# A change to a kernel

A Trainium2 kernel in Tile. Each change is traced through the code before it is run; then its result is given, and at the end why.

## The inputs

From the reference program:

~~~python
D_MODEL = 1024
BATCH = 1
SEQ = 1024
DEPTH = 2
N_MIXERS = 2
N_META = 16
EXPAND = 2
E_POOL = EXPAND * D_MODEL
POOL_WINDOWS = (2, 4, 8, 16)
N_POOL_GROUPS = len(POOL_WINDOWS)
POOL_GROUP_DIM = E_POOL // N_POOL_GROUPS
E_HGRN = EXPAND * D_MODEL
HGRN_HEAD_DIM = 128
N_HGRN_HEADS = E_HGRN // HGRN_HEAD_DIM
CHUNK = 64
PAD_FRONT = (-N_META) % CHUNK
N_POOL_LAYERS = (DEPTH + 1) // 2
N_HGRN_LAYERS = DEPTH // 2
EPS = 1e-6
kernel_name = "hybrid_pool_hgrn2_meta"
_drawn_inputs = setup_inputs
def setup_inputs(seed: int = 0) -> dict:
    key = jax.random.key(seed)
    ks = jax.random.split(key, 12)
    nrm = jax.random.normal
    f32 = jnp.float32
    return {
        "x": nrm(ks[0], (BATCH, SEQ, D_MODEL), f32),
        "meta_tokens": nrm(ks[1], (N_META, D_MODEL), f32),
        "norm_w": 1.0 + 0.05 * nrm(ks[2], (DEPTH, D_MODEL), f32),
        "pool_w_in": nrm(ks[3], (N_POOL_LAYERS, D_MODEL, 2 * E_POOL), f32) * D_MODEL ** -0.5,
        "pool_w_grp": nrm(ks[4], (N_POOL_LAYERS, N_POOL_GROUPS, POOL_GROUP_DIM, POOL_GROUP_DIM), f32) * POOL_GROUP_DIM ** -0.5,
        "pool_scale": 1.0 + 0.1 * nrm(ks[5], (N_POOL_LAYERS, E_POOL), f32),
        "pool_w_out": nrm(ks[6], (N_POOL_LAYERS, E_POOL, D_MODEL), f32) * E_POOL ** -0.5,
        "hgrn_w_in": nrm(ks[7], (N_HGRN_LAYERS, D_MODEL, 4 * E_HGRN), f32) * D_MODEL ** -0.5,
        "hgrn_lb_logits": 1.0 + 0.5 * nrm(ks[8], (DEPTH, E_HGRN), f32),
        "hgrn_o_norm": 1.0 + 0.05 * nrm(ks[9], (N_HGRN_LAYERS, E_HGRN), f32),
        "hgrn_w_out": nrm(ks[10], (N_HGRN_LAYERS, E_HGRN, D_MODEL), f32) * E_HGRN ** -0.5,
        "final_norm_w": 1.0 + 0.05 * nrm(ks[11], (D_MODEL,), f32),
    }
def setup_inputs(seed=0):
    import zlib
    import numpy as np
    out = dict(_drawn_inputs(seed))
    spreads = {}
    factors = {}
    for name, (base, spread) in spreads.items():
        noise = np.random.default_rng([zlib.crc32(name.encode()), seed]).standard_normal(out[name].shape)
        drawn = base * np.exp(spread * noise) if base else spread * noise
        out[name] = __import__('jax').numpy.asarray(drawn.astype(out[name].dtype))
    for name, factor in factors.items():
        out[name] = (out[name] * factor).astype(out[name].dtype)
    return out
~~~

## The kernel

This version passes the check below. Parts that the changes do not touch are left out, as marked.

~~~python
from contextlib import ExitStack
import concourse.bass as bass
import concourse.tile as tile
from concourse import mybir
from concourse.masks import make_identity
from concourse._compat import with_exitstack
F32 = mybir.dt.float32
F32R = mybir.dt.float32r
U8 = mybir.dt.uint8
AF = mybir.ActivationFunctionType
ALU = mybir.AluOpType
P = 128
D = 1024
KD = D // P
META = 16
SEQ = 1024
L = META + SEQ
NT = SEQ // P
E = 2048
ME = E // P
WINDOWS = (2, 4, 8, 16)
HEADS = 16
EPS = 1e-6
CH = 260
PT = 2 * CH
TP = (
# ... lines 27 to 29 left out
TT = [(0, META)] + [(META + i * P, P) for i in range(NT)]
PRODUCTS = ("P1", "P2", "P6", "P5", "P7", "P3", "P4")
OPENS = ("P1", "P2", "P5")
BANK_A = ("P1", "P6", "P7", "P4")
PIECES = {
# ... lines 35 to 37 left out
LOOK = 3
LB_MIN = -3.4
@with_exitstack
def kernel_body(
    ctx: ExitStack,
    tc: tile.TileContext,
    x: bass.AP,
    meta_tokens: bass.AP,
    norm_w: bass.AP,
    pool_w_in: bass.AP,
# ... lines 48 to 50 left out
    hgrn_w_in: bass.AP,
    hgrn_lb_logits: bass.AP,
    hgrn_o_norm: bass.AP,
    hgrn_w_out: bass.AP,
    final_norm_w: bass.AP,
    out: bass.AP,
):
    nc = tc.nc
    vec, act, pool, pe = nc.vector, nc.scalar, nc.gpsimd, nc.tensor
    mul, add, sub = ALU.mult, ALU.add, ALU.subtract
    cst = ctx.enter_context(tc.tile_pool(name="cst", bufs=1))
    wp = ctx.enter_context(tc.tile_pool(name="wp", bufs=1))
    ps_mm = ctx.enter_context(tc.tile_pool(name="ps_mm", bufs=3, space=bass.MemoryType.PSUM))
    ps_at = ctx.enter_context(tc.tile_pool(name="ps_at", bufs=2, space=bass.MemoryType.PSUM))
    dr = ctx.enter_context(tc.tile_pool(name="dr", bufs=1, space=bass.MemoryType.DRAM))
    x = x.rearrange("b l d -> (b l) d")
    outf = out.rearrange("b l d -> (b l) d")
    h_dram = dr.tile([SEQ, D], F32, tag="h", name="h_dram")
    u_dram = dr.tile([ME, P, L], F32, tag="u", name="u_dram")
    s_dram = dr.tile([ME, P, L], F32, tag="s", name="s_dram")
    g_dram = dr.tile([HEADS, P, L], F32, tag="g", name="g_dram")
    a_dram = dr.tile([HEADS, P, SEQ], F32, tag="a", name="a_dram")
    def mmbanks():
        return ps_mm.tile([P, 2, 512], F32, tag="mm", name="mm")
    def atbank():
        return ps_at.tile([P, 512], F32, tag="at", name="at")
    ident = cst.tile([P, P], F32, tag="ident", name="ident")
    make_identity(nc, ident)
    nhalf = cst.tile([P, 16], F32, tag="nhalf", name="nhalf")
    pool.memset(nhalf, -0.5)
    invc = cst.tile([P, 16], F32, tag="invc", name="invc")
    for i in range(15):
        pool.memset(invc[:, i : i + 1], 1.0 / (i + 1))
    m32 = cst.tile([P, 512], U8, tag="m32", name="m32")
    def rstd_into(r, ssq, tn, n, dim):
        vec.tensor_scalar(r[:tn, :n], ssq[:tn, :n], 1.0 / dim, EPS, mul, add)
        pool.tensor_tensor(r[:tn, :n], r[:tn, :n], nhalf[:tn, :n], ALU.pow)
    def small(name, bufs=4):
        return cst.tile([P, 16], F32, tag=name, name=name, bufs=bufs)
    def rawtile():
        return wp.tile([P, 1024], F32, tag="raw", name="raw", bufs=3)
    vr = [rawtile()[:48, :P], rawtile()[:32, :P]]
    nc.sync.dma_start(vr[0][0:32], hgrn_lb_logits.rearrange("a (k p) -> (a k) p", p=P))
    nc.sync.dma_start(vr[0][32:48], norm_w.rearrange("a (k p) -> (a k) p", p=P))
    nc.sync.dma_start(vr[1][0:16], pool_scale.rearrange("a (k p) -> (a k) p", p=P))
    nc.sync.dma_start(vr[1][16:32], hgrn_o_norm.rearrange("a (k p) -> (a k) p", p=P))
    vecs = cst.tile([P, 80], F32, tag="vecs", name="vecs")
    nw = [vecs[:, 32:40], vecs[:, 40:48]]
    pscale = vecs[:, 48:64]
    onorm = vecs[:, 64:80]
    for v, o in ((vr[0], 0), (vr[1], 48)):
        n = v.shape[0]
        b = atbank()
        pe.transpose(out=b[:, :n], in_=v, identity=ident[:n, :n])
        vec.tensor_copy(vecs[:, o : o + n], b[:, :n])
    lbd = cst.tile([P, 16], F32, tag="lbd", name="lbd")
    vec.tensor_tensor(lbd, vecs[:, 16:32], vecs[:, 0:16], sub)
    lm = small("lm", 1)
    vec.tensor_reduce(lm[:, 0:1], lbd, op=ALU.min, axis=mybir.AxisListType.X)
    fps = atbank()
    pe.transpose(out=fps[:1, :P], in_=lm[:, 0:1], identity=ident)
    vec.tensor_reduce(lm[0:1, 1:2], fps[:1, :P], op=ALU.min, axis=mybir.AxisListType.X)
    vec.tensor_scalar(lm[0:1, 2:3], lm[0:1, 1:2], LB_MIN, None, ALU.is_ge)
    flag = cst.tile([1, 1], mybir.dt.int32, tag="flag", name="flag")
    vec.tensor_copy(flag, lm[0:1, 2:3])
    lb = cst.tile([P, 16], F32, tag="lb", name="lb")
    oml = cst.tile([P, 16], F32, tag="oml", name="oml")
    act.activation(lb, lbd, AF.Sigmoid)
    vec.tensor_scalar(oml, lb, -1.0, 1.0, mul, add)
    def split(hi, lo, src):
        act.copy(hi, src)
        vec.tensor_tensor(lo, src, hi.bitcast(F32), sub)
    def by4(ap):
        return ap.rearrange("p (s c t) -> p s c t", s=2, c=2)
    def whole(fast):
        es = ExitStack()
        un = es.enter_context(tc.tile_pool(name="un", bufs=1))
        n_units = 38 if fast else 36
        gen = None if fast else es.enter_context(tc.tile_pool(name="gen", bufs=1))
        def unit(name, dtype=F32):
            return un.tile([P, L], dtype, tag="u", name=name, bufs=n_units)
        def half(name):
            return un.tile([P, 2, CH], F32, tag="h", name=name, bufs=8)
        now, due = [0], {}
        def later(k, fn):
            due.setdefault(now[0] + k, []).append(fn)
        raw_views, raws, feed, fed = [], {}, [], []
        def rawid(view):
            raw_views.append(view)
            return len(raw_views) - 1
        def ensure(i):
            for j in range(len(raws), min(i + 1, len(raw_views))):
                raws[j] = rawtile()
                if j < 2:
                    vec.tensor_copy(raws[j][:8, 0:1], stat[0][:8, 0:1])
                v = raw_views[j]
                nc.sync.dma_start(raws[j].rearrange("p (a b) -> p a b", b=v.shape[2]), v)
        limit, spare = [7], [2]
        def fill():
            while feed and len(fed) < LOOK and limit[0] > 0:
                fed.append(feed.pop(0)())
                limit[0] -= 1
        def need():
            if not fed:
                fed.append(feed.pop(0)())
                limit[0] -= 1
            return fed.pop(0)
        def tick():
            now[0] += 1
            for fn in due.pop(now[0] - 1, []):
                fn()
            fill()
        def wslot():
            if spare[0] > 0:
                spare[0] -= 1
                return unit("w", F32R)[:, :1024].rearrange("p (h k) -> p h k", h=2)
            return wp.tile([P, 2, 512], F32R, tag="w", name="w", bufs=5)
        def split_w(src):
            w = wslot()
            if len(src.shape) == 3:
                hi, lo = (w[:, i].rearrange("p (a b) -> p a b", b=src.shape[2]) for i in range(2))
            else:
                hi, lo = w[:, 0], w[:, 1]
            split(hi, lo, src)
            return w
        def pair(view1, view2):
            i1, i2 = rawid(view1), rawid(view2)
            st = {}
            def blocks():
                r1, r2 = raws[i1], raws[i2]
                return r1[:, :512], r1[:, 512:], r2[:, :512], r2[:, 512:]
            def p1():
                ensure(i2)
                return split_w(blocks()[0])
            def p2():
                return split_w(blocks()[1])
            def p6():
                a11, a12, a21, a22 = blocks()
                s1, s2 = (half(n).rearrange("p a b -> p (a b)")[:, :512] for n in ("S1", "S2"))
                st["s1"], st["s2"] = s1, s2
                vec.tensor_tensor(s1, a21, a22, add)
                vec.tensor_tensor(s2, s1, a11, sub)
                return split_w(s2)
            def p5():
                ensure(i2 + 1)
                return split_w(st["s1"])
            def p7():
                a11, a12, a21, a22 = blocks()
                vec.tensor_tensor(a21, a11, a21, sub)
                return split_w(a21)
            def p3():
                a11, a12, a21, a22 = blocks()
                vec.tensor_tensor(a12, a12, st["s2"], sub)
                return split_w(a12)
            def p4():
                ensure(i2 + 2)
                return split_w(blocks()[3])
            feed.extend((p1, p2, p6, p5, p7, p3, p4))
        T = {n: [None, None] for n in PRODUCTS}
        def make_T(p, hn):
            d = {}
            def put(name, srcs):
                hi, lo = (unit(f"T{s}", F32R).rearrange("p (k t) -> p k t", k=4) for s in "hl")
                for i, s in enumerate(srcs):
                    n = s.shape[1]
                    split(hi[:, i * n : (i + 1) * n], lo[:, i * n : (i + 1) * n], s)
                T[name][p] = (hi, lo)
            def B(k, c):
                return [hn[2 * k + i].rearrange("p k (c t) -> p k c t", c=2)[:, :, c] for i in range(2)]
            def diff(name, xs, ys):
                t = unit("T").rearrange("p (k t) -> p k t", k=4)
                for i in range(2):
                    vec.tensor_tensor(t[:, 2 * i : 2 * i + 2], xs[i], ys[i], sub)
                d[name] = t
            def halves(t):
                return [t[:, 0:2], t[:, 2:4]]
            def s1():
                put("P1", B(0, 0))
            def s2():
                put("P2", B(1, 0))
            def s3():
                diff("1", B(0, 1), B(0, 0))
                diff("2", B(1, 1), halves(d["1"]))
                put("P6", [d["2"]])
            def s4():
                put("P5", [d["1"]])
                diff("4", B(1, 0), halves(d["2"]))
            def s5():
                diff("3", B(1, 1), B(0, 1))
                put("P7", [d["3"]])
            def s6():
                put("P3", B(1, 1))
                put("P4", [d["4"]])
            return [s1, s2, s3, s4, s5, s6]
        stat = [None]
        def load_tokens(p, i):
            t0, tn = TP[p][i]
            ht = unit("ht")
            nc.sync.dma_start(ht[:tn, :D], meta_tokens if t0 == 0 else x[t0 - META : t0 - META + tn])
            return ht
        def tokens(p, w, ys=None, hts=None, lag=2):
            hn, held = [], {}
            def first(i):
                t0, tn = TP[p][i]
                o = t0 - p * PT
                ht, sq = hts.pop(0) if hts else load_tokens(p, i), unit("sq")
                ssq, r = small("ssq", 3), small("rstd", 4)
                if ys is not None:
                    for h in range(2):
                        b = atbank()
                        for k in range(4):
                            kk = h * 4 + k
                            pe.transpose(
                                out=b[:tn, k * P : (k + 1) * P], in_=ys[kk // 2][:, kk % 2, o : o + tn], identity=ident
                            )
                        hh = ht[:tn, h * 512 : h * 512 + 512]
                        vec.tensor_tensor(hh, hh, b[:tn], add)
                    if t0 > 0:
                        nc.sync.dma_start(h_dram[t0 - META : t0 - META + tn], ht[:tn, :D])
                act.activation(sq[:tn, :D], ht[:tn, :D], AF.Square, accum_out=ssq[:tn, 0:1])
                rstd_into(r, ssq, tn, 1, D)
                if i == 3:
                    stat[0] = r
                if ys is None:
                    vec.tensor_scalar(sq[:tn, :D], ht[:tn, :D], r[:tn, 0:1], None, mul)
                else:
                    act.activation(sq[:tn, :D], ht[:tn, :D], AF.Copy, scale=r[:tn, 0:1])
                held[i] = sq
            def second(i):
                if not hn:
                    hn.extend(unit("hn").rearrange("p (k t) -> p k t", k=2) for _ in range(4))
                t0, tn = TP[p][i]
                o = t0 - p * PT
                xt = held.pop(i)
                b = mmbanks().rearrange("p h (k t) -> p (h k) t", t=P)
                for k in range(KD):
                    pe.transpose(out=b[:, k, :tn], in_=xt[:tn, k * P : (k + 1) * P], identity=ident[:tn, :tn])
                for j in range(4):
                    ks = slice(2 * j, 2 * j + 2)
                    if j == 0 or (j == 2 and ys is not None):
                        for k in (2 * j, 2 * j + 1):
                            act.activation(hn[j][:, k % 2, o : o + tn], b[:, k, :tn], AF.Copy, scale=w[:, k : k + 1])
                    else:
                        ww = w[:, ks].unsqueeze(2).to_broadcast([P, 2, tn])
                        vec.tensor_tensor(hn[j][:, :, o : o + tn], b[:, ks, :tn], ww, mul)
            n = len(TP[p])
            steps = []
            for i in range(n + lag):
                def step(i=i):
                    if i < n:
                        first(i)
                    if i >= lag:
                        second(i - lag)
                steps.append(step)
            return steps + make_T(p, hn)
        def products(passes, m, m2, kept=None):
            s = slice(passes[0], passes[-1] + 1)
            a = x_ = None
            for i, name in enumerate(PRODUCTS):
                if kept is not None and len(kept) == 7:
                    w = kept[i]
                    if i >= 2:
                        limit[0] += 1
                else:
                    w = need()
                    if kept is not None:
                        kept.append(w)
                if name == "P1":
                    a = mmbanks()
                elif name == "P2":
                    x_ = mmbanks()
                b = a if name in BANK_A else x_
                for p in passes:
                    th, tl = T[name][p]
                    for k in range(4):
                        ks = slice(k * P, (k + 1) * P)
                        o = b[:, p, :CH]
                        first = name in OPENS and k == 0
                        kw = dict(skip_group_check=True)
                        pe.matmul(o, lhsT=w[:, 0, ks], rhs=th[:, k], start=first, stop=False, **kw)
                        pe.matmul(o, lhsT=w[:, 0, ks], rhs=tl[:, k], start=False, stop=False, **kw)
                        pe.matmul(o, lhsT=w[:, 1, ks], rhs=th[:, k], start=False, stop=k == 3, **kw)
                bs = b[:, s, :CH]
                if name in ("P1", "P6", "P5"):
                    t = half(name)
                    act.copy(t[:, s], bs)
                    if name == "P1":
                        p1 = t
                    elif name == "P6":
                        u2 = t
                    else:
                        p5 = t
                elif name == "P2":
                    m(s, 0, bs, p1[:, s])
                elif name == "P7":
                    m2(s, 1, bs, p5[:, s])
                elif name == "P3":
                    m(s, 1, bs, u2[:, s])
                else:
                    m2(s, 0, bs, None)
                tick()
        w_in0 = pool_w_in[0].rearrange("(k p) n -> p k n", p=P)
        def cols(w, t):
            return w[:, :, t * P : (t + 1) * P]
        def make_mask():
            mt = unit("mt")[:, :512]
            mv = mt.rearrange("p (c b i) -> p c b i", c=4, b=4)
            pool.memset(mt, 1.0)
            pool.affine_select(mv, mv, [[0, 4], [-32, 4], [0, 32]], ALU.is_ge, 0.0, base=0, channel_multiplier=1)
            pool.affine_select(mv, mv, [[0, 4], [32, 4], [1, 32]], ALU.is_ge, 0.0, base=0, channel_multiplier=-1)
            pool.tensor_copy(m32, mt)
# ... lines 362 to 365 left out
            def put_v(s, c, bs, other):
                vec.tensor_tensor(v4[:, s, c], other, bs, add)
                done[0] += s.stop - s.start
                if done[0] == 4:
                    later(1, lambda: pooled(t, v))
# ... lines 371 to 401 left out
        def group(p, g):
            us = []
            for k in range(4):
                ur = half("ur").rearrange("p a b -> p (a b)")
                nc.sync.dma_start(ur, u_dram[g * 4 + k][:, p * PT : (p + 1) * PT])
                u = unit("u", F32R).rearrange("p (h t) -> p h t", h=2)
                split(u[:, 0], u[:, 1], ur)
                us.append(u)
            ready_u[p, g] = us
# ... lines 411 to 429 left out
        def mm3(ps, w, xs, first, last):
            for k in range(4):
                ks = slice(k * P, (k + 1) * P)
                for c in range(2):
                    cs = slice(c * CH, (c + 1) * CH)
                    o = ps[:, c, :CH]
                    pe.matmul(o, lhsT=w[:, 0, ks], rhs=xs[k][:, 0, cs], start=first and k == 0, stop=False)
                    pe.matmul(o, lhsT=w[:, 0, ks], rhs=xs[k][:, 1, cs], start=False, stop=False)
                    pe.matmul(o, lhsT=w[:, 1, ks], rhs=xs[k][:, 0, cs], start=False, stop=last and k == 3)
        def out_stage(p, a):
            hs = []
            for m in range(KD):
                if m % 2 == 0:
                    hs.append(unit("h").rearrange("p (k t) -> p k t", k=2))
                if m == 5 and p == 0:
                    group(1, 0)
                if m == 5 and p == 1:
                    ahead.extend(load_tokens(1, i) for i in range(3))
                ps = mmbanks()
                for q in range(4):
                    mm3(ps, need(), [a[4 * q + i] for i in range(4)], q == 0, q == 3)
                    tick()
                act.copy(hs[-1][:, m % 2].rearrange("p (c t) -> p c t", c=2), ps[:, :, :CH])
            return hs
        def feed_grp():
            for g in range(4):
                gv = pool_w_grp[0, g].rearrange("(k p) n -> p k n", p=P)
                for jj in range(2):
                    i = rawid(gv[:, :, jj * 256 : jj * 256 + 256])
                    def one(i=i, j=0):
                        ensure(i + 1)
                        return split_w(raws[i].rearrange("p (k b) -> p k b", k=4)[:, :, j * P : (j + 1) * P])
                    feed.extend((one, lambda one=one: one(j=1)))
        def feed_out():
            ov = pool_w_out[0].rearrange("(k p) d -> p k d", p=P)
            for m in range(KD):
                for kk in range(2):
                    i = rawid(ov[:, kk * 8 : kk * 8 + 8, m * P : (m + 1) * P])
                    def one(i=i, j=0):
                        ensure(i + 1)
                        return split_w(raws[i][:, j * 512 : j * 512 + 512])
                    feed.extend((one, lambda one=one: one(j=1)))
        w_in1 = hgrn_w_in[0].rearrange("(k p) n -> p k n", p=P)
        def view1(t):
            return [cols(w_in1, "qfig".index(part) * ME + t // 2) for part in ("qg", "fi")[t % 2]]
        last = []
        def mixer1(steps):
            masks = {}
            def blocks(ap, h):
                v = ap.rearrange("p (b two i) -> p b two i", two=2, i=h)
                return v[:, :, 0], v[:, :, 1]
# ... lines 481 to 485 left out
                    def put(s, c, bs, other):
                        o = q4[:, s, c]
                        sig = half("sig")[:, s]
                        src = bs
                        if other is not None:
                            vec.tensor_tensor(o, other, bs, add)
                            src = o
                        act.activation(sig, src, AF.Sigmoid)
                        vec.scalar_tensor_tensor(o, src, oml[:, n : n + 1], sig, mul, mul)
# ... lines 495 to 497 left out
                    def put(s, c, bs, other):
                        o = f4[:, s, c]
                        src = bs
                        if other is not None:
                            vec.tensor_tensor(o, other, bs, add)
                            src = o
                        act.activation(k4[:, s, c], src, AF.Sigmoid, scale=-1.0)
                        act.activation(o, src, AF.Sigmoid)
                        vec.tensor_scalar(o, o, oml[:, n : n + 1], lb[:, n : n + 1], mul, add)
# ... lines 507 to 509 left out
                    def put(s, c, bs, other):
                        o = t4[:, s, c]
                        if other is not None:
                            vec.tensor_tensor(o, other, bs, add)
                        else:
                            act.copy(o, bs)
                else:
                    def put(s, c, bs, other):
                        o, sig = half("g")[:, s], half("sig")[:, s]
                        src = bs
                        if other is not None:
                            vec.tensor_tensor(o, other, bs, add)
                            src = o
                        act.activation(sig, src, AF.Sigmoid)
                        vec.tensor_tensor(o, src, sig, mul)
                        nc.sync.dma_start(by4(g_dram[n])[:, s, c], o)
                return put
            def advance(Q, K, h, fcur, fnext):
                nq, nk = Q.shape[1] // (2 * h), K.shape[1] // (2 * h)
                qe, qo = blocks(Q, h)
                ke, ko = blocks(K, h)
                fe, fo = blocks(fcur, 1)
                vec.tensor_tensor(ke, ke, fo[:, fo.shape[1] - nk :].broadcast_to([P, nk, h]), mul)
                vec.tensor_tensor(qo, qo, fe[:, fe.shape[1] - nq :].broadcast_to([P, nq, h]), mul)
                vec.tensor_tensor(fnext, fe[:, :, 0], fo[:, :, 0], mul)
            def rect(Q, ke, h):
                b = atbank().rearrange("p (c i) -> p c i", i=P)
                q2 = Q.rearrange("p (c b two i) -> p c b two i", c=NT // 2, two=2, i=h)
                for c in range(NT // 2):
                    pe.matmul(b[:, c], lhsT=ke[:, c * P : (c + 1) * P], rhs=q2[:, c, :, 1], start=True, stop=True)
                A4 = A.rearrange("p (c d t) -> p c d t", d=2, t=P)
                for j in range(P // h):
                    d, s0 = divmod(2 * j * h, P)
                    js = slice(j * h, (j + 1) * h)
                    act.copy(A4[s0 : s0 + h, :, d, s0 + h : s0 + 2 * h], b[js, :, js])
            def evens(K0, h, ke):
                act.copy(ke.rearrange("p (b i) -> p b i", i=h), blocks(K0, h)[0])
            def intra_fast(Q, K, F, Fe):
                K0 = K[:, META:]
                F3, Z3 = (a.rearrange("p (b i) -> p b i", i=16) for a in (F, Zt))
                X = unit("X")
                iX = F
                en = cst.tile([P, 65, 2], F32, tag="en", name="en", bufs=2)
                ends, iends = en[:, :, 0:1], en[:, :, 1:2]
                ee, eo = ends[:, 1::2], ends[:, 2::2]
                def run():
                    vec.tensor_copy(Z3[:, :, 0], F3[:, :, 0])
                    vec.memset(F3[:, :, 0], 0.0)
                    vec.tensor_tensor_scan(X, F, Zt, 0.0, mul, add)
                    act.copy(ends, X.rearrange("p (b i) -> p b i", i=16)[:, :, 15:16])
                def inv(i):
                    s = slice(i * CH, (i + 1) * CH)
                    vec.reciprocal(iX[:, s], X[:, s])
                def scale_q():
                    vec.tensor_tensor(Q, Q, X[:, META:], mul)
                def scale_k():
                    act.copy(iends, iX.rearrange("p (b i) -> p b i", i=16)[:, :, 15:16])
                    vec.tensor_tensor(K, K, iX, mul)
                    vec.tensor_scalar(K[:, :META], K[:, :META], ends[:, 0], None, mul)
                def scale_e():
                    qe, ke = blocks(Q, 16)[0], blocks(K0, 16)[0]
                    vec.tensor_tensor(qe, qe, iends[:, 1::2].broadcast_to([P, 32, 16]), mul)
                    vec.tensor_tensor(ke, ke, ee.broadcast_to([P, 32, 16]), mul)
                def score(b0):
                    b = atbank()
                    for c in range(4):
                        cs = slice((b0 + c) * P, (b0 + c + 1) * P)
                        pe.matmul(b[:, c * P : (c + 1) * P], lhsT=K0[:, cs], rhs=Q[:, cs], start=True, stop=True)
                    vec.copy_predicated(A[:, b0 * P : b0 * P + 512], m32, b)
                def to32():
                    q32, k32 = (a.rearrange("p (b i) -> p b i", i=32) for a in (Q, K0))
                    vec.tensor_tensor(k32, k32, eo.broadcast_to([P, 32, 32]), mul)
                    vec.tensor_tensor(q32, q32, ee.broadcast_to([P, 32, 32]), mul)
                    vec.tensor_tensor(Fe[:, 24:56], ee[:, :, 0], eo[:, :, 0], mul)
                do = {"run": run, "scale_q": scale_q, "scale_k": scale_k, "scale_e": scale_e, "to32": to32}
                do.update({f"inv{i}": lambda i=i: inv(i) for i in range(4)})
                do.update({f"score{i}": lambda i=i: score(4 * i) for i in range(2)})
                return do
            def intra(Q, K, F, Fe):
                K0 = K[:, META:]
                Ft = unit("Ft")
                def band(prod, masked):
                    nn = prod.shape[1]
                    ph = gen.tile([P, 512], F32R, tag="ph", name="ph")
                    pl = gen.tile([P, 512], F32R, tag="pl", name="pl")
                    for o in range(0, nn, 512):
                        split(ph, pl, prod[:, o : o + 512])
                        b = atbank()
                        pe.matmul(b, lhsT=masks["ones"], rhs=ph, start=True, stop=False)
                        pe.matmul(b, lhsT=masks["ones"], rhs=pl, start=False, stop=True)
                        masked(o, b)
                prod = unit("prod")[:, :SEQ]
                vec.tensor_tensor(prod, Q, K0, mul)
                band(prod, lambda o, b: vec.copy_predicated(A[:, o : o + 512], masks["diag"].rearrange("p a b -> p (a b)"), b))
                vec.tensor_tensor(Q, Q, F[:, META:], mul)
                qe, qo = blocks(Q, 1)
                ke, ko = blocks(K0, 1)
                ae, ao = blocks(A, 1)
                p1 = unit("p1")[:, :512]
                vec.tensor_tensor(p1, qo[:, :, 0], ke[:, :, 0], mul)
                band(p1, lambda o, b: vec.copy_predicated(ao[:, :, 0], masks[1], b))
                fcur, o = F, 0
                for h in (1, 2, 4, 8, 16):
                    nxt = fcur.shape[1] // 2
                    fnext = Ft[:, o : o + nxt] if h < 16 else Fe[:, 24:56]
                    o += nxt
                    if h > 1:
                        b = atbank()
                        for c in range(NT):
                            cs = slice(c * P, (c + 1) * P)
                            pe.matmul(b[:, c * 64 : (c + 1) * 64], lhsT=K0[:, cs], rhs=blocks(Q[:, cs], h)[1], start=True, stop=True)
                        vec.copy_predicated(
                            blocks(A, h)[1],
                            masks[h].rearrange("p (b i) -> p b i", i=h),
                            b.rearrange("p (b i) -> p b i", i=h),
                        )
                    advance(Q, K if h < 16 else K0, h, fcur, fnext)
                    fcur = fnext[:, 1:] if h == 8 else fnext
            def scan(n, Q, K, F, ti):
                K0 = K[:, META:]
                Fe = cst.tile([P, 64], F32, tag="Fe", name="Fe", bufs=2)
                dec = Fe[:, 16:24]
                tl = {}
                def turn_v():
                    V = tl["V"] = unit("V")[:, :SEQ].rearrange("p (c v) -> p c v", v=P)
                    Vm = tl["Vm"] = cst.tile([P, P], F32, tag="Vm", name="Vm", bufs=2)
                    for b0 in (0, 4, 8):
                        nb = min(4, 9 - b0)
                        b = atbank().rearrange("p (c v) -> p c v", v=P)
                        for c in range(nb):
                            t0, tn = TT[(b0 + c + 1) % 9]
                            pe.transpose(out=b[:tn, c], in_=ti[:, t0 : t0 + tn], identity=ident)
                        if b0 < 8:
                            act.copy(V[:, b0 : b0 + 4], b)
                        else:
                            pool.memset(Vm, 0.0)
                            act.copy(Vm[:META], b[:META, 0])
                def e32():
                    tl["KE"] = unit("KE")[:, :SEQ].rearrange("p (h t) -> p h t", h=2)
                    evens(K0, 32, tl["KE"][:, 0])
                def l32():
                    rect(Q, tl["KE"][:, 0], 32)
                    advance(Q, K0, 32, Fe[:, 24:56], Fe[:, 0:16])
                    evens(K0, 64, tl["KE"][:, 1])
                def l64():
                    rect(Q, tl["KE"][:, 1], 64)
                    advance(Q, K0, 64, Fe[:, 0:16], dec)
                def turn_k():
                    KT = tl["KT"] = unit("KT")[:, :SEQ].rearrange("p (c v) -> p c v", v=P)
                    for b0 in (0, 4):
                        b = atbank().rearrange("p (c v) -> p c v", v=P)
                        for c in range(4):
                            t0, tn = TT[(b0 + c + 1) % 8]
# ... lines 663 to 669 left out
                def states():
                    KT, V, Vm = tl["KT"], tl["V"], tl["Vm"]
                    S = tl["S"] = unit("S")[:, :SEQ].rearrange("p (c v) -> p c v", v=P)
# ... lines 673 to 686 left out
                def outs():
                    S, V = tl["S"], tl["V"]
# ... lines 689 to 694 left out
                    for b0 in (0, 4):
                        b = atbank().rearrange("p (c v) -> p c v", v=P)
                        for c in range(4):
                            cc = b0 + c
                            cs = slice(cc * P, (cc + 1) * P)
                            pe.matmul(b[:, c], lhsT=A[:, cs], rhs=V[:, cc], start=True, stop=False)
                            pe.matmul(b[:, c], lhsT=Q[:, cs], rhs=S[:, cc], start=False, stop=True)
                        act.copy(on[b0 // 4], b)
                        for c in range(4):
                            cc = b0 + c
                            sq = cst.tile([P, P], F32, tag="sqo", name="sqo")
                            act.activation(sq, on[b0 // 4][:, c], AF.Square, accum_out=ssq[:, cc : cc + 1])
                    rstd_into(r, ssq, P, NT, P)
                def normed():
                    on, r = tl["on"], tl["r"]
                    for cc in range(NT):
                        o = on[cc // 4][:, cc % 4]
                        act.activation(o, o, AF.Copy, scale=r[:, cc : cc + 1])
                def gated():
                    on = tl["on"]
                    og = unit("og")[:, :SEQ]
                    for b0 in (0, 4):
                        b = atbank()
                        for c in range(4):
                            pe.transpose(out=b[:, c * P : (c + 1) * P], in_=on[b0 // 4][:, c], identity=ident)
                        s = slice(b0 * P, b0 * P + 512)
                        vec.scalar_tensor_tensor(og[:, s], b, onorm[:, n : n + 1], tl["g"][b0 // 4], mul, mul)
                    if n < HEADS - 1:
                        nc.sync.dma_start(a_dram[n], og)
                    else:
                        last.append(og)
                do = {
                    "turn_v": turn_v, "turn_k": turn_k, "states": states, "outs": outs, "normed": normed, "gated": gated,
                    "e32": e32, "l32": l32, "l64": l64,
                }
                if fast:
                    do.update(intra_fast(Q, K, F, Fe))
                else:
                    do["score0"] = lambda: intra(Q, K, F, Fe)
                for name, k in PIECES.items():
                    if name in do:
                        later(k, do[name])
            spread(steps)
            st = {}
            puts = [[consumer(part, 0, st) for part in parts] for parts in ("qg", "fi")]
            for p in range(2):
                for put in puts:
                    products((p,), *put)
                if p == 0:
                    flush()
            A = unit("A")[:, :SEQ]
            vec.memset(A, 0.0)
            if fast:
                Zt = unit("Zt")
                vec.memset(Zt, 0.0)
            else:
                masks["ones"] = ones = gen.tile([P, P], F32R, tag="ones", name="ones")
                pool.memset(ones.bitcast(F32), 1.0)
                mt = unit("mt")[:, :512]
                for h in (1, 2, 4, 8, 16):
                    nb = 64 // h
                    mv = mt.rearrange("p (c b i) -> p c b i", c=8, b=nb)
                    pool.memset(mt, 1.0)
                    pool.affine_select(mv, mv, [[0, 8], [-2 * h, nb], [0, h]], ALU.is_ge, 0.0, base=0, channel_multiplier=1)
                    pool.affine_select(mv, mv, [[0, 8], [2 * h, nb], [0, h]], ALU.is_ge, 0.0, base=h - 1, channel_multiplier=-1)
                    masks[h] = gen.tile([P, 512], U8, tag=f"mask{h}", name=f"mask{h}")
                    pool.tensor_copy(masks[h], mt)
                masks["diag"] = mdiag = gen.tile([P, 4, P], U8, tag="mdiag", name="mdiag")
                for c in range(4):
                    pool.tensor_copy(mdiag[:, c], ident)
            for n in range(HEADS):
                if n > 0:
                    st = {}
                    for parts in ("qg", "fi"):
                        products((0, 1), *[consumer(part, n, st) for part in parts])
                scan(n, st["Q"], st["K"], st["F"], st["ti"])
            out1()
        def out1():
            wo, ready = {}, {}
            ROUNDS = ((0, 3), (3, 3), (6, 2))
            fnw = unit("fnw")
            nc.sync.dma_start(fnw[:, :D], final_norm_w.partition_broadcast(P))
            def prep(r, n):
                if (r, n) == (0, HEADS - 1):
                    flush()
                if r == 0:
                    raw = rawtile()
                    nc.sync.dma_start(raw, hgrn_w_out[0, n * P : (n + 1) * P])
                    wh, wl = unit("woh", F32R), unit("wol", F32R)
                    split(wh[:, :D], wl[:, :D], raw)
                    wo[n] = (wh, wl)
                t0, nt = ROUNDS[r]
                ts = slice(t0 * P, (t0 + nt) * P)
                if n < HEADS - 1:
                    ar = half("ar").rearrange("p a b -> p (a b)")[:, : nt * P]
                    nc.sync.dma_start(ar, a_dram[n][:, ts])
                else:
                    ar = last[0][:, ts]
                w = wslot()
                split(w[:, 0, : nt * P], w[:, 1, : nt * P], ar)
                return w
            todo = [(r, n) for r in range(len(ROUNDS)) for n in range(HEADS)]
            nxt = [0]
            def fetch(upto):
                while nxt[0] < min(upto, len(todo)):
                    ready[todo[nxt[0]]] = prep(*todo[nxt[0]])
                    nxt[0] += 1
            def proj(ps, w, n, i):
                wh, wl = wo[n]
                ts = slice(i * P, (i + 1) * P)
                for nh in range(2):
                    s = slice(nh * 512, nh * 512 + 512)
                    pe.matmul(ps[i][nh], lhsT=w[:, 0, ts], rhs=wh[:, s], start=n == 0, stop=False)
                    pe.matmul(ps[i][nh], lhsT=w[:, 0, ts], rhs=wl[:, s], start=False, stop=False)
                    pe.matmul(ps[i][nh], lhsT=w[:, 1, ts], rhs=wh[:, s], start=False, stop=n == HEADS - 1)
            for r, (tt0, nt) in enumerate(ROUNDS):
                ps = {}
                for n in range(HEADS - 3):
                    fetch(r * HEADS + n + 3)
                    w = ready.pop((r, n))
                    for i in range(nt):
                        if n == 0:
# ... lines 817 to 821 left out
                fetch((r + 1) * HEADS + 2)
                late = [ready.pop((r, n)) for n in range(HEADS - 3, HEADS)]
                for i in range(nt):
                    t0 = (tt0 + i) * P
                    h, sq = unit("hres"), unit("sq")
                    nc.sync.dma_start(h[:, :D], h_dram[t0 : t0 + P])
                    for j, w in enumerate(late):
                        proj(ps, w, HEADS - 3 + j, i)
                    ssq, rs = small("ssq", 3), small("rstd", 4)
                    for nh in range(2):
                        s = slice(nh * 512, nh * 512 + 512)
                        vec.tensor_tensor(h[:, s], h[:, s], ps[i][nh], add)
                        act.activation(sq[:, s], h[:, s], AF.Square, accum_out=ssq[:, nh : nh + 1])
                    vec.tensor_tensor(ssq[:, 2:3], ssq[:, 0:1], ssq[:, 1:2], add)
                    rstd_into(rs, ssq[:, 2:3], P, 1, D)
                    for nh in range(2):
                        s = slice(nh * 512, nh * 512 + 512)
                        vec.scalar_tensor_tensor(h[:, s], h[:, s], rs[:, 0:1], fnw[:, s], mul, mul)
                        nc.sync.dma_start(outf[t0 : t0 + P, s], h[:, s])
        def spread(steps, gap=1, first=0):
            for i, fn in enumerate(steps):
                later(first + i * gap, fn)
        def flush():
            while due:
                now[0] += 1
                for fn in due.pop(now[0] - 1, []):
                    fn()
        def early(n, tiles, view):
            for t in list(range(n)) * 2 + list(range(n, tiles)):
                pair(*view(t))
        early(0, ME, lambda t: (cols(w_in0, t), cols(w_in0, ME + t)))
        for _ in range(2):
            feed_grp()
            feed_out()
        early(2, 2 * HEADS, view1)
        hts = [[load_tokens(0, i) for i in range(len(TP[0]))]]
        for i, fn in enumerate(tokens(0, nw[0], hts=hts[0])):
            fn()
            if i == 3:
                ensure(1)
                hts.append([load_tokens(1, i) for i in range(len(TP[1]))])
            if i == len(TP[0]):
                fill()
        if fast:
            later(40, make_mask)
        spread(tokens(1, nw[0], hts=hts[1]))
        c0, kept = v_gate(0), []
        products((0,), *c0, kept)
        flush()
        products((1,), *c0, kept)
        limit[0] = len(feed)
        for t in range(1, ME):
            if t == ME - 1:
                later(3, lambda: group(0, 0))
            products((0, 1), *v_gate(t))
        flush()
        a = grp_stage(0)
        ahead = []
        hs = out_stage(0, a)
        spread(tokens(0, nw[1], hs), 2)
        a = grp_stage(1)
        hs = out_stage(1, a)
        flush()
        mixer1(tokens(1, nw[1], hs, ahead, 3))
        es.close()
    go = nc.values_load(flag[0:1, 0:1], min_val=0, max_val=1)
    with tc.If(go > 0) as fork:
        whole(True)
    with fork.Else():
        whole(False)
_INS = [
    "x", "meta_tokens", "norm_w", "pool_w_in", "pool_w_grp", "pool_scale", "pool_w_out",
    "hgrn_w_in", "hgrn_lb_logits", "hgrn_o_norm", "hgrn_w_out", "final_norm_w",
]
_OUTS = [((1, 1024, 1024), "float32")]
def kernel(**inputs):
    import numpy as _np
# ... lines 899 to 904 left out
    for name in _INS:
        a = _np.ascontiguousarray(inputs[name])
        arrays[f"in_{name}_dram"] = a
        args.append(nc.dram_tensor(f"in_{name}_dram", a.shape, _mybir.dt.from_np(a.dtype), kind="ExternalInput").ap())
    for i, (shape, dtype) in enumerate(_OUTS):
        dt = _mybir.dt.from_np(_np.dtype(dtype))
        args.append(nc.dram_tensor(f"out_{i}_dram", shape, dt, kind="ExternalOutput").ap())
    with _tile.TileContext(nc) as tc:
        kernel_body(tc, *args)
    r = _run(nc, [arrays], core_ids=[0])
    got = tuple(r.results[0][f"out_{i}_dram"] for i in range(len(_OUTS)))
    return got[0]
~~~

## The check

Each version is built for the chip and then run in the instruction-level simulator with its race detector on. The run must end, and the outputs must be finite and agree with the reference within bounds. A version can fail by a data race, a semaphore race, a deadlock, NaN or inf, wrong values, a read of memory that it has not written, or a refusal by the build. The simulator fills memory that was never written with NaN and refuses most reads of bytes that still belong to an earlier tile. Tile gives a tile its slot at its first write; tiles of one tag take their slots in the order in which the code first writes them, while other ready work may be reordered; a deadlock over slots is found when the kernel is built.

## Change 1, to the kernel above

~~~diff
--- before.py
+++ after.py
@@ -60,6 +60,7 @@
     mul, add, sub = ALU.mult, ALU.add, ALU.subtract
     cst = ctx.enter_context(tc.tile_pool(name="cst", bufs=1))
     wp = ctx.enter_context(tc.tile_pool(name="wp", bufs=1))
+    un = ctx.enter_context(tc.tile_pool(name="un", bufs=1))
     ps_mm = ctx.enter_context(tc.tile_pool(name="ps_mm", bufs=3, space=bass.MemoryType.PSUM))
     ps_at = ctx.enter_context(tc.tile_pool(name="ps_at", bufs=2, space=bass.MemoryType.PSUM))
     dr = ctx.enter_context(tc.tile_pool(name="dr", bufs=1, space=bass.MemoryType.DRAM))
@@ -70,6 +71,15 @@
     s_dram = dr.tile([ME, P, L], F32, tag="s", name="s_dram")
     g_dram = dr.tile([HEADS, P, L], F32, tag="g", name="g_dram")
     a_dram = dr.tile([HEADS, P, SEQ], F32, tag="a", name="a_dram")
+    def unit(name, dtype=F32, n=L):
+        return un.tile([P, n], dtype, tag="u", name=name, bufs=38)
+    def half(name):
+        return un.tile([P, 2, CH], F32, tag="h", name=name, bufs=8)
+    def load_tokens(p, i):
+        t0, tn = TP[p][i]
+        ht = unit("ht")
+        nc.sync.dma_start(ht[:tn, :D], meta_tokens if t0 == 0 else x[t0 - META : t0 - META + tn])
+        return ht
     def mmbanks():
         return ps_mm.tile([P, 2, 512], F32, tag="mm", name="mm")
     def atbank():
@@ -89,11 +99,13 @@
         return cst.tile([P, 16], F32, tag=name, name=name, bufs=bufs)
     def rawtile():
         return wp.tile([P, 1024], F32, tag="raw", name="raw", bufs=3)
+    rows0 = []
     vr = [rawtile()[:48, :P], rawtile()[:32, :P]]
     nc.sync.dma_start(vr[0][0:32], hgrn_lb_logits.rearrange("a (k p) -> (a k) p", p=P))
     nc.sync.dma_start(vr[0][32:48], norm_w.rearrange("a (k p) -> (a k) p", p=P))
     nc.sync.dma_start(vr[1][0:16], pool_scale.rearrange("a (k p) -> (a k) p", p=P))
     nc.sync.dma_start(vr[1][16:32], hgrn_o_norm.rearrange("a (k p) -> (a k) p", p=P))
+    rows0.extend(load_tokens(0, i) for i in range(len(TP[0])))
     vecs = cst.tile([P, 80], F32, tag="vecs", name="vecs")
     nw = [vecs[:, 32:40], vecs[:, 40:48]]
     pscale = vecs[:, 48:64]
@@ -123,14 +135,6 @@
     def by4(ap):
         return ap.rearrange("p (s c t) -> p s c t", s=2, c=2)
     def whole(fast):
-        es = ExitStack()
-        un = es.enter_context(tc.tile_pool(name="un", bufs=1))
-        n_units = 38 if fast else 36
-        gen = None if fast else es.enter_context(tc.tile_pool(name="gen", bufs=1))
-        def unit(name, dtype=F32):
-            return un.tile([P, L], dtype, tag="u", name=name, bufs=n_units)
-        def half(name):
-            return un.tile([P, 2, CH], F32, tag="h", name=name, bufs=8)
         now, due = [0], {}
         def later(k, fn):
             due.setdefault(now[0] + k, []).append(fn)
@@ -141,8 +145,6 @@
         def ensure(i):
             for j in range(len(raws), min(i + 1, len(raw_views))):
                 raws[j] = rawtile()
-                if j < 2:
-                    vec.tensor_copy(raws[j][:8, 0:1], stat[0][:8, 0:1])
                 v = raw_views[j]
                 nc.sync.dma_start(raws[j].rearrange("p (a b) -> p a b", b=v.shape[2]), v)
         limit, spare = [7], [2]
@@ -242,12 +244,6 @@
                 put("P3", B(1, 1))
                 put("P4", [d["4"]])
             return [s1, s2, s3, s4, s5, s6]
-        stat = [None]
-        def load_tokens(p, i):
-            t0, tn = TP[p][i]
-            ht = unit("ht")
-            nc.sync.dma_start(ht[:tn, :D], meta_tokens if t0 == 0 else x[t0 - META : t0 - META + tn])
-            return ht
         def tokens(p, w, ys=None, hts=None, lag=2):
             hn, held = [], {}
             def first(i):
@@ -269,25 +265,29 @@
                         nc.sync.dma_start(h_dram[t0 - META : t0 - META + tn], ht[:tn, :D])
                 act.activation(sq[:tn, :D], ht[:tn, :D], AF.Square, accum_out=ssq[:tn, 0:1])
                 rstd_into(r, ssq, tn, 1, D)
-                if i == 3:
-                    stat[0] = r
                 if ys is None:
-                    vec.tensor_scalar(sq[:tn, :D], ht[:tn, :D], r[:tn, 0:1], None, mul)
+                    dg = cst.tile([P, P], F32, tag="Vm", name="dg", bufs=2)
+                    pool.tensor_scalar(dg[:tn, :tn], ident[:tn, :tn], r[:tn, 0:1], None, mul)
+                    held[i] = ht, dg
                 else:
                     act.activation(sq[:tn, :D], ht[:tn, :D], AF.Copy, scale=r[:tn, 0:1])
-                held[i] = sq
+                    held[i] = sq, None
             def second(i):
                 if not hn:
                     hn.extend(unit("hn").rearrange("p (k t) -> p k t", k=2) for _ in range(4))
                 t0, tn = TP[p][i]
                 o = t0 - p * PT
-                xt = held.pop(i)
+                xt, dg = held.pop(i)
                 b = mmbanks().rearrange("p h (k t) -> p (h k) t", t=P)
                 for k in range(KD):
-                    pe.transpose(out=b[:, k, :tn], in_=xt[:tn, k * P : (k + 1) * P], identity=ident[:tn, :tn])
+                    xk = xt[:tn, k * P : (k + 1) * P]
+                    if dg is None:
+                        pe.transpose(out=b[:, k, :tn], in_=xk, identity=ident[:tn, :tn])
+                    else:
+                        pe.matmul(b[:, k, :tn], lhsT=xk, rhs=dg[:tn, :tn], start=True, stop=True)
                 for j in range(4):
                     ks = slice(2 * j, 2 * j + 2)
-                    if j == 0 or (j == 2 and ys is not None):
+                    if j % 2 == 0:
                         for k in (2 * j, 2 * j + 1):
                             act.activation(hn[j][:, k % 2, o : o + tn], b[:, k, :tn], AF.Copy, scale=w[:, k : k + 1])
                     else:
@@ -590,8 +590,7 @@
                 Ft = unit("Ft")
                 def band(prod, masked):
                     nn = prod.shape[1]
-                    ph = gen.tile([P, 512], F32R, tag="ph", name="ph")
-                    pl = gen.tile([P, 512], F32R, tag="pl", name="pl")
+                    ph, pl = masks["hl"][:, :512], masks["hl"][:, 512:1024]
                     for o in range(0, nn, 512):
                         split(ph, pl, prod[:, o : o + 512])
                         b = atbank()
@@ -748,18 +747,20 @@
                 Zt = unit("Zt")
                 vec.memset(Zt, 0.0)
             else:
-                masks["ones"] = ones = gen.tile([P, P], F32R, tag="ones", name="ones")
-                pool.memset(ones.bitcast(F32), 1.0)
+                masks["hl"], ones = unit("hl", F32R), unit("ones", F32R)
+                masks["ones"] = ones[:, :P]
+                pool.memset(masks["ones"].bitcast(F32), 1.0)
+                mu = unit("masks", U8, 4 * L)
                 mt = unit("mt")[:, :512]
-                for h in (1, 2, 4, 8, 16):
+                for i, h in enumerate((1, 2, 4, 8, 16)):
                     nb = 64 // h
                     mv = mt.rearrange("p (c b i) -> p c b i", c=8, b=nb)
                     pool.memset(mt, 1.0)
                     pool.affine_select(mv, mv, [[0, 8], [-2 * h, nb], [0, h]], ALU.is_ge, 0.0, base=0, channel_multiplier=1)
                     pool.affine_select(mv, mv, [[0, 8], [2 * h, nb], [0, h]], ALU.is_ge, 0.0, base=h - 1, channel_multiplier=-1)
-                    masks[h] = gen.tile([P, 512], U8, tag=f"mask{h}", name=f"mask{h}")
+                    masks[h] = mu[:, i * 512 : (i + 1) * 512]
                     pool.tensor_copy(masks[h], mt)
-                masks["diag"] = mdiag = gen.tile([P, 4, P], U8, tag="mdiag", name="mdiag")
+                masks["diag"] = mdiag = mu[:, 2560:3072].rearrange("p (a b) -> p a b", b=P)
                 for c in range(4):
                     pool.tensor_copy(mdiag[:, c], ident)
             for n in range(HEADS):
@@ -854,10 +855,10 @@
             feed_grp()
             feed_out()
         early(2, 2 * HEADS, view1)
-        hts = [[load_tokens(0, i) for i in range(len(TP[0]))]]
+        hts = [list(rows0)]
         for i, fn in enumerate(tokens(0, nw[0], hts=hts[0])):
             fn()
-            if i == 3:
+            if i == 0:
                 ensure(1)
                 hts.append([load_tokens(1, i) for i in range(len(TP[1]))])
             if i == len(TP[0]):
@@ -883,7 +884,6 @@
         hs = out_stage(1, a)
         flush()
         mixer1(tokens(1, nw[1], hs, ahead, 3))
-        es.close()
     go = nc.values_load(flag[0:1, 0:1], min_val=0, max_val=1)
     with tc.If(go > 0) as fork:
         whole(True)
~~~

### Trace

1. The hunks, in order.
 - Pool `un` moves out of `whole` to the body: tag "u" has 38 slots and tag "h" has 8, in both branches. `load_tokens` moves out with `unit` and `half`.
 - `rows0` holds the units of `load_tokens(0, i)`, DMAed before `tc.If`.
 - `es`, `gen` and `n_units` go. The `vec.tensor_copy(raws[j]...stat...)` in `ensure` and `stat` go.
 - `first` builds `dg` (cst, tag "Vm", bufs 2) on GpSimd and holds `ht, dg`. `second` uses a matmul against `dg`, and evacuation takes ACT for `j % 2 == 0`.
 - The slow branch puts `ph`/`pl`, `ones` and the masks in three units: "hl", "ones", "masks".
 - `hts = [list(rows0)]`. The second load block moves from i == 3 to i == 0, and `es.close()` goes.

2. Space. A unit is 1040 × 4 = 4160 bytes, and 38 of them are 158080. The fast branch already had 38 units and 8 halves, so its sum is unchanged. The slow branch had 36 × 4160 + `gen` (2048 × 2 + 512 + 5 × 512 + 512 = 7680) = 157440, so it grows by 640 bytes to what the fast branch had. `unit("masks", U8, 4 * L)` is 4160 one-byte elements, the same slot size. There is no overflow.

3. Is the scaled transpose right? `pe.matmul(b[:, k, :tn], lhsT=xk, rhs=dg[:tn, :tn])` has lhsT [tn, 128] and rhs [tn, tn], giving [128, tn] = xk.T · diag(r). That equals the old transpose of scaled rows. `dg` is written over [:tn, :tn] before it is read. Rows [:tn, :D] of `ht` are loaded in full, so no NaN meets a zero of `dg`.

4. PSUM under those matmuls. k = 0..3 fall in bank 0 and 4..7 in bank 1, each with `start=True, stop=True`. The Trainium skill's PSUM page says that `first_mm` clears bits and not data, and nothing here accumulates later. ACT (j = 0) and VectorE (j = 1) read one bank, and Tile orders same-bank accesses of two engines. This closes on that ordering.

5. `pool.tensor_scalar(dg, ident, r[:tn, 0:1], None, mul)`: all operands are in SBUF, so the rule that GpSimd has no PSUM access is kept.

6. Does `dg` with two slots deadlock under lag 2? In step 2, `first(2)` writes the third `dg` before `second(0)` in code. That write waits for the matmuls of `second(0)`, which need `ht` 0, `dg` 0 and an mm bank. Of the units first written before `hn`, the `sq` of `first(2)` does not depend on the third `dg`. There is no cycle. Later "Vm" tiles use the same shape and bufs.

7. The removed `stat` copy only delayed the first weight DMAs. `vr` occupied two of three raw slots and is read by the first transposes, so `raws[0]` and `raws[1]` find slots without it. `hts[1]` at i == 0 adds units early: 5 + 5 with a few `sq` is far below 38.

8. `rows0`: who reads these tiles? They get their slots before the fork through the DMAs. Both calls take `hts = [list(rows0)]`, so `hts.pop(0)` empties only a copy. The readers of each tile are therefore `act.activation(sq..., ht...)` and the matmuls in `whole(True)`, and the same instructions again in `whole(False)`. When does a slot of `rows0` come back to tag "u"?

9. A tile's release depends on all its accessors, and the last ones stand in the Else body. An If body is scheduled as a discrete unit, with nothing outside interleaved. While the If body is laid out, the Else reads have not been placed, so the release cannot stand before the end of that body. In the code before the change, every "u" and "h" tile belonged to a pool opened and closed inside one branch, and the raw tiles `vr` had their last reader before `tc.If`, so no rotating tile crossed the fork.

10. How many tiles cross? `PT = 520` with a 16-row meta tile and tiles of at most 128 rows gives at least five (16 + 128 × 3 + 120). The `TP` lines are left out, but 520 rows need at least five tiles in any case. That leaves 38 − 5 = 33 "u" slots inside the fast branch.

11. Does the fast branch need more than 33 at once? In mixer1, `products((0, 1), ...)` runs for n = 1..15, reading `T[name][p]` for seven names, two passes, hi and lo: 28 units live to the last head. `A` and `Zt` make 30. A head then holds what `st["Q"], st["K"], st["F"], st["ti"]` name. Their allocation is in the left-out part of `consumer`; if they are units, that is 34, before `X`, `V`, `KE`, `KT` and `S`.

12. A count wholly from printed lines: in out1, `wo[n] = (wh, wl)` keeps 16 × 2 = 32 units live to round 2. `fnw` is 33 and `last[0]` (an `og` unit, read by `prep(2, 15)`) is 34. In round 0, `h, sq = unit("hres"), unit("sq")` make 36. With 33 slots the thirty-fourth unit waits for a slot that only the Else body's reads, or the end of out1 itself, would free. The two waits close on each other.

13. The slow branch, briefly. Beside the 28 T units stand `A`, `hl`, `ones` and `masks`, 32 of 38, which leaves at most six for a head, with the five crossing tiles not yet counted. Before it was 36 − 29 = seven. `intra` with Q, K, F, V, `Ft` and `prod` fills six. Whether that closes a cycle depends on the left-out bodies, so it stays only a risk, and of the same kind.

14. Ranking. Arithmetic, PSUM use, operand legality and space all close. The fault met first is the five token units whose last readers lie in the other branch, leaving 33 slots where printed lines need 36. It would be found while the fast branch is built. The remaining doubt is whether the builder frees a tile separately per branch, in which case the version could well pass. The forecast is a slot deadlock.

Verdict before the run: it deadlocks (chance of passing: 36 in 100).

### Result

The version deadlocked.

~~~text
DeadlockException: Deadlock detected!
Tile Vm_9656 (needed by I-9671, InstMemset from kernel.py::644) is waiting for a slot of tag 'Vm' (without tag= or offset=, a tile's tag is its name) of pool 'cst' (bufs=2); all of that tag's slots are held by Vm_8430, Vm_9032.
Tile Zt_8358 (needed by I-8359, InstMemset from kernel.py::748) is waiting for a slot of tag 'u' of pool 'un' (bufs=38); all of that tag's slots are held by A_8356, F_7574, K_7575, Q_7573, Th_6564, Th_6635, Th_6703, Th_6765, Th_6831, Th_6894, Th_6900, Th_7939, Th_7963, Th_7993, Th_8015, Th_8044, Th_8064, Th_8070, Tl_6565, Tl_6636, Tl_6704, Tl_6766, Tl_6832, Tl_6895, Tl_6901, Tl_7940, Tl_7964, Tl_7994, Tl_8016, Tl_8045, Tl_8065, Tl_8071, ht_107, ht_109, ht_111, ht_113, ht_115, ti_7576.
Tile at_8443 (needed by I-8444, InstMatmult from kernel.py::640) is waiting for a slot of tag 'at' (without tag= or offset=, a tile's tag is its name) of pool 'ps_at' (bufs=2); all of that tag's slots are held by at_8431, at_8437.
Tile raw_8786 (needed by I-8787, InstDMACopy from kernel.py::149) is waiting for a slot of tag 'raw' (without tag= or offset=, a tile's tag is its name) of pool 'wp' (bufs=3); all of that tag's slots are held by raw_8395, raw_8511, raw_8664.
Tile mm_8669 (needed by I-8670, InstMatmult from kernel.py::330) is waiting for a slot of tag 'mm' (without tag= or offset=, a tile's tag is its name) of pool 'ps_mm' (bufs=3); all of that tag's slots are held by mm_8364, mm_8400, mm_8631.
If the tiles on a line above must be live at the same time, raise bufs= for their tag or give some of them another tag.
  line 912, in kernel: with _tile.TileContext(nc) as tc:
~~~

## Trying a fix

Steps 8 to 12 found it: `Zt_8358` lacks a "u" slot because `ht_107` to `ht_115`, the five `rows0` tiles, stay held for the Else readers. Those tiles must serve as long-lived storage in each branch. Step 13's tighter slow branch is eased by moving `ones` to the "en" slots.

~~~diff
--- before.py
+++ after.py
@@ -209,9 +209,12 @@
                 return split_w(blocks()[3])
             feed.extend((p1, p2, p6, p5, p7, p3, p4))
+        def row_or_unit(i, name):
+            return rows0[i][:, :L].bitcast(F32R) if i < len(rows0) else unit(name, F32R)
         T = {n: [None, None] for n in PRODUCTS}
         def make_T(p, hn):
             d = {}
             def put(name, srcs):
-                hi, lo = (unit(f"T{s}", F32R).rearrange("p (k t) -> p k t", k=4) for s in "hl")
+                i0 = 2 * PRODUCTS.index(name) + len(rows0) * p
+                hi, lo = (row_or_unit(i0 + j, f"T{s}").rearrange("p (k t) -> p k t", k=4) for j, s in enumerate("hl"))
                 for i, s in enumerate(srcs):
                     n = s.shape[1]
@@ -748,5 +751,6 @@
                 vec.memset(Zt, 0.0)
             else:
-                masks["hl"], ones = unit("hl", F32R), unit("ones", F32R)
+                masks["hl"] = unit("hl", F32R)
+                ones = cst.tile([P, P], F32R, tag="en", name="ones", bufs=2)
                 masks["ones"] = ones[:, :P]
                 pool.memset(masks["ones"].bitcast(F32), 1.0)
@@ -782,5 +786,5 @@
                     raw = rawtile()
                     nc.sync.dma_start(raw, hgrn_w_out[0, n * P : (n + 1) * P])
-                    wh, wl = unit("woh", F32R), unit("wol", F32R)
+                    wh, wl = row_or_unit(2 * n, "woh"), row_or_unit(2 * n + 1, "wol")
                     split(wh[:, :D], wl[:, :D], raw)
                     wo[n] = (wh, wl)
~~~

Five of the pass 0 T operands, then five of the `wo` operands, occupy `rows0` after the token reads, so the 33 other slots carry five fewer tiles in both tight phases. The slow branch has 36 units beside "hl" and "masks", as before; `ones` takes 512 bytes of an "en" slot of 520. The left-out group stage, with `rows0` idle, and the F32R views of F32 tiles remain risks. Chance of passing: 73 in 100.

The patched version was refused by the build.

~~~text
DOES NOT COMPILE: [INTERNAL_ERROR] [NCC_INLA001] Unhandled exception with message: === BIR verification failed ===
Reason: Instruction output is consumed by FP32r matmult I-343 but is not rounded to FP32r
Instruction: I-108
Opcode: DMACopy
Instruction Source: (DMACopy: I-108)Source Kernel "kernel:"File "kernel.py",line 81
Output index: 0
Argument AP:
Access Pattern: [[1040,16],[1,1024]]
Offset: 0
Memory Location: {ht_107}@SB<0,54624>(128x4160)#Internal DebugInfo: <ht_107||[128, 1040]>
[cut]
~~~

### A second try, on top of the first

The first try's patch fell short: the slot message is gone, but its own `row_or_unit` views broke a build rule. The message, cut at its end, names I-108, the DMA into `ht_107` (16 partitions, 1024 elements), and FP32r matmul I-343, which reads that memory location. `put` placed a T operand there through `bitcast(F32R)`, and a plain DMA does not round to FP32r. So crossing tiles can host only data that no FP32r matmul reads. T and `wo` need units again, and five crossing tiles find too few such hosts. A repair keeps one early load, the meta rows, whose tile becomes `A`: F32, needed in both branches, and first written after those reads. The other four loads go into each branch.

~~~diff
--- before.py
+++ after.py
@@ -106,5 +106,5 @@
     nc.sync.dma_start(vr[1][0:16], pool_scale.rearrange("a (k p) -> (a k) p", p=P))
     nc.sync.dma_start(vr[1][16:32], hgrn_o_norm.rearrange("a (k p) -> (a k) p", p=P))
-    rows0.extend(load_tokens(0, i) for i in range(len(TP[0])))
+    rows0.append(load_tokens(0, 0))
     vecs = cst.tile([P, 80], F32, tag="vecs", name="vecs")
     nw = [vecs[:, 32:40], vecs[:, 40:48]]
@@ -209,12 +209,9 @@
                 return split_w(blocks()[3])
             feed.extend((p1, p2, p6, p5, p7, p3, p4))
-        def row_or_unit(i, name):
-            return rows0[i][:, :L].bitcast(F32R) if i < len(rows0) else unit(name, F32R)
         T = {n: [None, None] for n in PRODUCTS}
         def make_T(p, hn):
             d = {}
             def put(name, srcs):
-                i0 = 2 * PRODUCTS.index(name) + len(rows0) * p
-                hi, lo = (row_or_unit(i0 + j, f"T{s}").rearrange("p (k t) -> p k t", k=4) for j, s in enumerate("hl"))
+                hi, lo = (unit(f"T{s}", F32R).rearrange("p (k t) -> p k t", k=4) for s in "hl")
                 for i, s in enumerate(srcs):
                     n = s.shape[1]
@@ -745,5 +742,5 @@
                 if p == 0:
                     flush()
-            A = unit("A")[:, :SEQ]
+            A = rows0[0][:, :SEQ]
             vec.memset(A, 0.0)
             if fast:
@@ -786,5 +783,5 @@
                     raw = rawtile()
                     nc.sync.dma_start(raw, hgrn_w_out[0, n * P : (n + 1) * P])
-                    wh, wl = row_or_unit(2 * n, "woh"), row_or_unit(2 * n + 1, "wol")
+                    wh, wl = unit("woh", F32R), unit("wol", F32R)
                     split(wh[:, :D], wl[:, :D], raw)
                     wo[n] = (wh, wl)
@@ -860,5 +857,5 @@
             feed_out()
         early(2, 2 * HEADS, view1)
-        hts = [list(rows0)]
+        hts = [rows0 + [load_tokens(0, i) for i in range(1, len(TP[0]))]]
         for i, fn in enumerate(tokens(0, nw[0], hts=hts[0])):
             fn()
~~~

One tile crosses the fork and 37 units rotate. In the fast mixer `A` needs none of them, so T and `Zt` leave 8 for heads, as in the passing kernel; in the slow one T, "hl" and "masks" leave 7, also as before. The projection's 36 units fit 37. No FP32r matmul reads the crossing tile. The risks are that tile's writes in one branch before its reads in the other, and faults the first two messages hid. Chance of passing: 82 in 100.

The patched version passed the check.

The run confirms that the fault is gone with one tile crossing the fork; the patched version was not run on a chip. This is a cure. It gives up the load before the fork for four of the five token tiles. The first try's "must serve as long-lived storage" is false, since those four merely stopped crossing. "find too few such hosts" was never tested. No run tested the move of `ones` to "en" alone.

## Why change 1 failed

A rotating slot returns only after the last access to its tile. `hts = [list(rows0)]` gives a tile first written before the fork readers in both bodies, so the whole first body must do without its slot. The message and the code show this. Before the change, "u" tiles were allocated inside a branch from that branch's own pool.

The first try met a second rule of the build: a tile that an FP32r matmul reads may not be written by a plain DMA from a kernel input, which does not round to FP32r. The build applied this to the plain DMA that had filled the same tile earlier, although `split` writes the T operand after it.

On a chip. The build stops while the instructions are being ordered, so no program exists and nothing reaches a chip.

The trace in hindsight. The forecast was right. Steps 8 to 11 decided it and hold. Step 11 left open whether `Q`, `K`, `F` and `ti` are units, since `consumer` is partly left out; the message lists all four under tag "u". The stop comes at `Zt`, before the `out1` point of step 12. Step 14's doubt about a release per branch is settled by the held `ht` tiles. The slow-branch risk of step 13 was not tested by itself; the patched version has 37 − 30 = 7 slots there beside the T tiles, "hl" and "masks", as many as before the change.

To carry over. When tiles of a rotating tag are first written before a `tc.If` and still accessed in the Else body or after the fork, subtract them from that tag's `bufs` for the whole first branch and recount what that branch keeps live.
